# Conformer-style mLSTM block and two attention layers with memory and feed-forward

A Trainium2 kernel in Tile, and a series of changes to it. Each change is traced through the code, then its result is given.

The kernel keeps the activations as eight `[P, S]` tiles `self.x` and runs a convolution and mLSTM block, then two attention layers, each with a memory attention and a feed-forward part. Most weights are packed on the host into units of eight 128-wide tiles, loaded by DMA on the sync queue and split into a high and a low F32R part; `mm3` sums three matmuls of these parts into a PSUM bank. ScalarE does the activations and many of the copies, VectorE and GpSimd the elementwise work. Python generators, interleaved by `weave`, `both` and `pipe`, set the order in which the code writes its instructions. Tile derives the waits from that order and hands out the slots of each tag, among them 22 "big", 24 "hs", 12 "q", 8 "t" and 8 PSUM banks.

## The inputs

The reference program's inputs, by name, type and shape:

~~~text
x: float32 [1, 512, 1024]
c: float32 [1, 1024]
w_ada: float32 [1, 1024, 6144]
b_ada: float32 [1, 6144]
norm_mix_g: float32 [1, 1024]
w_in: float32 [1, 1024, 8200]
b_in: float32 [1, 8200]
conv_dw_w: float32 [1, 31, 1024]
conv_dw_b: float32 [1, 1024]
conv_ln_g: float32 [1, 1024]
conv_ln_b: float32 [1, 1024]
w_conv_pw: float32 [1, 1024, 1024]
b_conv_pw: float32 [1, 1024]
qk_conv_w: float32 [1, 4, 2048]
qk_conv_b: float32 [1, 2048]
mlstm_norm_g: float32 [1, 1024]
w_out: float32 [1, 1024, 1024]
norm_ffn_g: float32 [1, 1024]
w_ffn_up: float32 [1, 1024, 5632]
w_ffn_down: float32 [1, 2816, 1024]
final_norm_g: float32 [1024]
mem_2: float32 [1, 256, 1024]
positions_2: int32 [1, 512]
g_mix_2: float32 [2, 1024]
g_ffn_2: float32 [2, 1024]
g_mem_2: float32 [1024]
g_final_2: float32 [1024]
w_mem_kv_2: float32 [2, 1024, 512]
a_w_in_2: float32 [1, 1024, 2672]
a_kv_norm_2: float32 [1, 256]
a_w_uk_2: float32 [1, 256, 8, 96]
a_w_uv_2: float32 [1, 256, 8, 128]
a_w_out_2: float32 [1, 1280, 1024]
b_w_in_2: float32 [1, 1024, 1792]
b_sinks_2: float32 [1, 16]
b_w_out_2: float32 [1, 1280, 1024]
c_w_in_2: float32 [0, 1024, 3328]
c_w_out_2: float32 [0, 1280, 1024]
f_w_up_2: float32 [2, 1024, 5632]
f_conv_w_2: float32 [2, 3, 2816]
f_conv_b_2: float32 [2, 2816]
f_w_down_2: float32 [2, 2816, 1024]
~~~

## The kernel

This version passes the check below. Parts that the changes do not touch are left out, as marked.

~~~python
import numpy as np
import concourse.bass as bass
from concourse import mybir
F32 = mybir.dt.float32
F32R = mybir.dt.float32r
I32 = mybir.dt.int32
AF = mybir.ActivationFunctionType
ALU = mybir.AluOpType
AX = mybir.AxisListType
PSUM = bass.MemoryType.PSUM
P = 128
S = 512
D = 1024
KD = D // P
NB = S // P
FF = 2816
KF = FF // P
EPS = 1e-6
NEG = -1e30
TAKEN = -3e38
MEM = 256
UNIT = 1024
FF_GROUPS = (8, 8, 6)
FF_PLAIN = 6
FIRST = 6
LOWEST = -3.4e38
SLOT_W = {"big": 516}
SLOTS = {"hs": 24, "big": 22, "q": 12, "t": 8, "pt": 8, "rb": 1}
TWO_PI = 6.283185307179586
# ... lines 30 to 32 left out
def _t_stream(w):
    k, n = w.shape
    kt, nt = k // P, n // P
    t = w.reshape(kt, P, nt, P).transpose(2, 0, 1, 3).reshape(nt * kt, P, P)
    assert t.shape[0] % 8 == 0
    t = t.reshape(-1, 8, P, P).transpose(0, 2, 1, 3)
    return np.ascontiguousarray(t).reshape(-1, P, UNIT)
def _m_stream(w, width=512):
    k, n = w.shape
    kt, nc, per = k // P, n // width, UNIT // width
    assert kt % per == 0
    t = w.reshape(kt // per, per, P, nc, width).transpose(3, 0, 2, 1, 4)
    return np.ascontiguousarray(t).reshape(-1, P, UNIT)
def _th_stream(w):
    return np.concatenate([_m_stream(w[:, :512]), _t_stream(w[:, 512:])])
KORD = [0, 4, 1, 5, 2, 6, 3, 7]
def _ths_stream(w):
    first = w[:, :512].reshape(KD, P, 512)[KORD].reshape(D, 512)
    return np.concatenate([_m_stream(first), _t_stream(w[:, 512:])])
def _groups(w):
    f0 = 0
    for n in FF_GROUPS:
        yield w[f0 * P:(f0 + n) * P]
        f0 += n
def _t_groups(w):
    return np.concatenate([_t_stream(p) for p in _groups(w)])
def _m_groups(w):
    return np.concatenate([_m_stream(p) for p in _groups(w)])
def _wo(w, parts):
    return np.concatenate([_t_stream(np.concatenate([w[a:b] for a, b in p])) for p in parts])
def _cols(v):
    return np.ascontiguousarray(v.reshape(-1, P).T)
def _tile_cols(w, order):
    return np.concatenate([w[:, t * P:(t + 1) * P] for t in order], axis=1)
def _pad_cols(w, n):
    return np.concatenate([w, np.zeros((w.shape[0], n - w.shape[1]), w.dtype)], axis=1)
def _pairs(a, b):
    order = []
    for i in range(a):
        order += [i, b + i]
    return order
_VEC = [
    ("b_ada", 48), ("norm_mix_g", 8), ("b_glu", 16), ("dw_w", 248), ("dw_b", 8),
    ("ln_g", 8), ("ln_b", 8), ("b_pw", 8), ("qkc_w", 64), ("qkc_b", 16), ("b_qk", 16),
    ("b_o", 8), ("b_merge", 16), ("b_if", 1), ("mnorm_g", 8), ("nffn_g", 8), ("fin_g", 8),
    ("g_mix", 16), ("g_ffn", 16), ("g_mem", 8), ("kv_norm", 2), ("fc_w", 132), ("fc_b", 44),
]
_OFF = {}
_n = 0
for _name, _w in _VEC:
    _OFF[_name] = _n
    _n += _w
NVEC = _n
NFIRST = _OFF["b_glu"]
def layout(i):
    f = {k: np.asarray(v) for k, v in i.items()}
    w_in = f["w_in"][0]
    b_in = f["b_in"][0]
    o = {}
    o["xT"] = np.ascontiguousarray(f["x"][0].T)
    o["memT"] = np.ascontiguousarray(f["mem_2"][0].T)
    w_ada = f["w_ada"][0]
    o["ada"] = np.ascontiguousarray(w_ada.T).reshape(48, P, D)
    o["c"] = np.ascontiguousarray(f["c"])
    glu = _tile_cols(w_in[:, 0:2048], _pairs(8, 8))
    o["w_glu0"] = np.ascontiguousarray(glu[:, 0:FIRST * P]).reshape(KD, P, FIRST * P)
    o["w_glu"] = _t_stream(glu[:, FIRST * P:])
    order = []
    for h in range(4):
        order += [2 * h, 2 * h + 1, 8 + 2 * h, 9 + 2 * h]
    o["w_qk"] = _t_stream(_tile_cols(w_in[:, 2048:4096], order))
    o["w_v"] = _m_stream(w_in[:, 4096:5120])
    w_if = w_in[:, 6144:6152]
    z28 = np.zeros((D, 28), w_in.dtype)
    o["w_if"] = _t_stream(np.concatenate(
        [w_if[:, 4:8], z28, w_if[:, 0:4], z28, np.zeros((D, 64), w_in.dtype)], axis=1))
    w_o = w_in[:, 5120:6144]
    w_mg = w_in[:, 6152:8200]
    w_ogm = np.concatenate([w_o, w_mg[:, 1024:2048]], axis=1)
    o["w_ogm"] = _t_stream(_tile_cols(w_ogm, _pairs(8, 8)))
    o["w_gc"] = _t_stream(w_mg[:, 0:1024])
    o["w_pw"] = _th_stream(f["w_conv_pw"][0])
    o["w_out"] = _t_stream(f["w_out"][0])
    o["w_up"] = _ths_stream(_tile_cols(f["w_ffn_up"][0], _pairs(KF, KF)))
    o["w_down"] = _t_groups(f["w_ffn_down"][0])
    w_kv = f["w_mem_kv_2"]
    o["w_mem"] = np.concatenate([_m_stream(w_kv[l]) for l in range(2)])
    aw = f["a_w_in_2"][0]
    q, ckv, kr, qi, ki, wi, qm = np.split(aw, np.cumsum([1024, 256, 32, 1024, 64, 16]), axis=1)
    q = q.reshape(D, 8, 128)
    q = np.concatenate([q[:, :, 32:], q[:, :, :32]], axis=2).reshape(D, 1024)
    o["a_sm"] = _m_stream(_pad_cols(np.concatenate([ckv, kr, ki, wi], axis=1), 512))
    o["a_qi"] = _m_stream(qi)
    o["a_q"] = _m_stream(q)
    o["a_qm"] = _t_stream(qm)
    uk = f["a_w_uk_2"][0]
    uk = np.concatenate([uk, np.zeros((256, 8, 32), uk.dtype)], axis=2).reshape(256, 1024)
    o["a_uk"] = _t_stream(uk)
    o["a_uv"] = _m_stream(f["a_w_uv_2"][0].reshape(256, 1024))
    o["a_wo"] = _wo(f["a_w_out_2"][0], [[(1024, 1280), (0, 512)], [(512, 1024)]])
    bw = f["b_w_in_2"][0]
    o["b_q"] = _m_stream(bw[:, 0:1024])
    o["b_kv"] = _m_stream(bw[:, 1024:1536])
    o["b_qm"] = _t_stream(bw[:, 1536:1792])
    o["b_wo"] = _wo(f["b_w_out_2"][0], [[(0, 512)], [(1024, 1280), (512, 1024)]])
    for l in range(2):
        o[f"f_up{l}"] = _th_stream(_tile_cols(f["f_w_up_2"][l], _pairs(KF, KF)))
    o["f_down0"] = _t_groups(f["f_w_down_2"][0])
    o["f_down1"] = _m_groups(f["f_w_down_2"][1])
    def taps(w):
        k, ch = w.shape
        return w.reshape(k, ch // P, P).transpose(2, 1, 0).reshape(P, -1)
    b_if = np.zeros((P,), b_in.dtype)
    b_if[0:4] = b_in[6148:6152]
    b_if[32:36] = b_in[6144:6148]
    parts = {
        "b_ada": _cols(f["b_ada"][0]),
        "norm_mix_g": _cols(f["norm_mix_g"][0]), "b_glu": _cols(b_in[0:2048]),
        "dw_w": taps(f["conv_dw_w"][0]), "dw_b": _cols(f["conv_dw_b"][0]),
        "ln_g": _cols(f["conv_ln_g"][0]), "ln_b": _cols(f["conv_ln_b"][0]),
        "b_pw": _cols(f["b_conv_pw"][0]), "qkc_w": taps(f["qk_conv_w"][0]),
        "qkc_b": _cols(f["qk_conv_b"][0]), "b_qk": _cols(b_in[2048:4096]),
        "b_o": _cols(b_in[5120:6144]), "b_merge": _cols(b_in[6152:8200]), "b_if": b_if[:, None],
        "mnorm_g": _cols(f["mlstm_norm_g"][0]), "nffn_g": _cols(f["norm_ffn_g"][0]),
        "fin_g": _cols(f["final_norm_g"]), "g_mix": _cols(f["g_mix_2"].reshape(-1)),
        "g_ffn": _cols(f["g_ffn_2"].reshape(-1)), "g_mem": _cols(f["g_mem_2"]),
        "kv_norm": _cols(f["a_kv_norm_2"][0]),
        "fc_w": np.concatenate([taps(f["f_conv_w_2"][l]) for l in range(2)], axis=1),
        "fc_b": _cols(f["f_conv_b_2"].reshape(-1)),
    }
    o["vec"] = np.ascontiguousarray(np.concatenate([parts[n] for n, _ in _VEC], axis=1))
    o["b_v"] = np.ascontiguousarray(np.broadcast_to(b_in[4096:5120], (P, D)))
    o["g_fin"] = np.ascontiguousarray(np.broadcast_to(f["g_final_2"], (P, D)))
# ... lines 166 to 180 left out
NCONST = 3 * P + 24
class Net:
    def __init__(self, tc, io, out):
        self.tc = tc
        self.nc = tc.nc
        self.io = io
        self.out = out
        self.bg = []
# ... lines 189 to 196 left out
    def nm(self, s):
        self.n += 1
        return f"{s}_{self.n}"
    def ps(self):
        return self.psp.tile([P, 512], F32, name=self.nm("ps"), tag="ps")
    def sm(self, w, tag, dt=F32, bufs=3):
        return self.smp.tile([P, w], dt, name=self.nm(tag), tag=tag, bufs=bufs)
    def slot(self, tag, w=S, dt=F32):
        assert w <= SLOT_W.get(tag, S)
        return self.sp.tile([P, w], dt, name=self.nm(tag), tag=tag, bufs=SLOTS[tag])
    def t(self, w=S, dt=F32):
        return self.slot("t", w, dt)
    def two(self, tag, w=S):
        return self.slot(tag, w, F32R), self.slot(tag, w, F32R)
    def v(self, name, i=0, n=1):
        o = _OFF[name] + i
        return self.vec[:, o:o + n]
    def pull(self, n):
        self.owed += n
# ... lines 216 to 224 left out
    def flush(self):
        self.pull(1 << 30)
    def run_all(self, g):
        while True:
            try:
                next(g)
            except StopIteration as e:
                return e.value
    def weave(self, g, fill, rate=1.0):
        owed = 0.0
        while True:
            try:
                next(g)
            except StopIteration as e:
                res = e.value
                break
            owed += rate
            while owed >= 1.0:
                owed -= 1.0
                next(fill, None)
        self.run_all(fill)
        return res
    def pipe(self, n, first, second, ahead=2):
        outs, st = [], []
        for i in range(ahead):
            st.append((yield from first(i)))
        for i in range(n):
            outs.append((yield from second(i, st.pop(0))))
            if i + ahead < n:
                st.append((yield from first(i + ahead)))
        return outs
    def both(self, a, b):
        res = {}
        todo = [a, a, b]
        while todo:
            g = todo.pop(0)
            try:
                yield next(g)
                todo.append(g)
            except StopIteration as e:
                res[id(g)] = e.value
                todo = [t for t in todo if t is not g]
        return res[id(a)], res[id(b)]
    def take(self, g, n):
        for _ in range(n):
            yield next(g, None)
    def some(self, g, n):
        for _ in range(n):
            next(g, None)
    def unit(self, name, u, half, w=UNIT // 2):
        nc = self.nc
        st, wh, wl = (self.wp.tile([P, UNIT // 2], dt, name=self.nm(tag), tag=tag, bufs=bufs)
                      for tag, dt, bufs in (("st", F32, 4), ("wh", F32R, 4), ("wl", F32R, 4)))
        st, wh, wl = st[:, :w], wh[:, :w], wl[:, :w]
        nc.sync.dma_start(out=st, in_=self.io[name][u][:, half * w:(half + 1) * w])
        nc.scalar.copy(wh, st)
        self.units += 1
# ... lines 282 to 296 left out
    def mm3(self, out, lh, ll, rh, rl, start, stop):
        nc = self.nc
        nc.tensor.matmul(out, lh, rh, start=start, stop=False)
        nc.tensor.matmul(out, lh, rl, start=False, stop=False)
        nc.tensor.matmul(out, ll, rh, start=False, stop=stop)
# ... lines 302 to 329 left out
    def tmat(self, *a, **k):
        self.run_all(self.g_tmat(*a, **k))
    def g_mmat(self, name, u0, kt, xs, done, n=512, mid=(None, None), tail=0):
        pts = [self.ps() for _ in range(NB)]
        us = kt // 2
        last = []
        def part(b, k, wh, wl, c):
            r = slice(b * P, (b + 1) * P)
            xh, xl = xs[k]
            self.mm3(pts[b][:, :n], xh[:, r], xl[:, r], wh[:, c], wl[:, c], k == 0, k == kt - 1)
# ... lines 340 to 357 left out
    def mmat(self, *a, **k):
        self.run_all(self.g_mmat(*a, **k))
    def squares(self, acc, x, first, scale=None, w=S, add=None):
        nc = self.nc
        sq = acc if first else self.t(w)
        if scale is None:
            nc.scalar.activation(out=sq, in_=x, func=AF.Square)
        else:
            nc.scalar.activation(out=sq, in_=x, func=AF.Square, scale=scale)
        if not first:
            (add or nc.gpsimd).tensor_tensor(out=acc, in0=acc, in1=sq, op=ALU.add)
    def sumsq(self, tiles, add=None):
        acc = self.t()
        for k, x in enumerate(tiles):
            self.squares(acc, x, k == 0, add=add)
        return acc
# ... lines 374 to 387 left out
    def square(self, x, eng=None):
        sq = self.t()
        if eng is None:
            self.nc.scalar.activation(out=sq, in_=x, func=AF.Square)
        else:
            eng.tensor_tensor(out=sq, in0=x, in1=x, op=ALU.mult)
        return sq
    def bcast(self, rc, nb=NB, out=None):
        nc = self.nc
        pt = self.ps()
        dg = self.t(nb * P)
        nc.vector.tensor_mul(dg.rearrange("p (b s) -> p b s", b=nb),
                             self.ident.unsqueeze(1).to_broadcast([P, nb, P]),
                             rc[:, 0:nb].unsqueeze(2).to_broadcast([P, nb, P]))
        nc.tensor.matmul(pt[:, :nb * P], self.ones, dg, start=True, stop=True)
        if out == "psum":
            return pt
        if out is None:
            out = self.slot("rb")
        nc.scalar.copy(out[:, :nb * P], pt[:, :nb * P])
        return out
    def transpose(self, out, in_):
        p = in_.shape[0]
        self.nc.tensor.transpose(out, in_, self.ident[:p, :p])
    def setup(self):
        nc = self.nc
        cp = self.cp
        ones = cp.tile([P, P], F32, name="ones")
        nc.vector.memset(ones, 1.0)
        self.ones = ones
        eps = cp.tile([P, 1], F32, name="eps")
        nc.vector.memset(eps, EPS)
        self.eps = eps
        self.siluc = []
        for i in range(2):
            c = self.t()[0:1, :]
            nc.sync.dma_start(out=c, in_=self.io["c"][:, i * 512:(i + 1) * 512])
            nc.scalar.activation(out=c, in_=c, func=AF.Silu)
            pt = self.ps()
            nc.tensor.matmul(pt, ones[0:1, :], c, start=True, stop=True)
            self.siluc.append(self.slot("q"))
            nc.scalar.copy(self.siluc[i], pt)
        nc.scalar.activation(out=self.sm(1, "sd")[0:1, :], in_=c[:, 0:1], func=AF.Sqrt, scale=0.0,
                             bias=eps[0:1, :])
        self.x = []
        for k in range(KD):
            x = cp.tile([P, S], F32, name=f"x{k}")
            self.x.append(x)
            nc.sync.dma_start(out=x, in_=self.io["xT"][k * P:(k + 1) * P, :])
        vec = cp.tile([P, NVEC], F32, name="vec")
        nc.sync.dma_start(out=vec[:, :NFIRST], in_=self.io["vec"][:, :NFIRST])
        self.vec = vec
        cst = cp.tile([P, NCONST], F32, name="cst")
        nc.sync.dma_start(out=cst[:, :P], in_=self.io["const"][:, :P])
        self.cst = cst
        self.ident = cst[:, 0:P]
        self.band = cst[:, P:3 * P]
        self.inv = {32: cst[:, 3 * P:3 * P + 16], 16: cst[:, 3 * P + 16:3 * P + 24]}
        zeros = cp.tile([P, 2], F32, name="zeros")
        nc.vector.memset(zeros, 0.0)
        self.zeros = zeros
        self.mod = cp.tile([P, 48], F32, name="mod")
        self.aff = cp.tile([P, 16], F32, name="aff")
    def setup_rest(self):
        nc = self.nc
        nc.sync.dma_start(out=self.vec[:, NFIRST:], in_=self.io["vec"][:, NFIRST:])
        nc.sync.dma_start(out=self.cst[:, P:], in_=self.io["const"][:, P:])
    def rope_tables(self):
        nc = self.nc
        pi = self.cp.tile([P, NB], I32, name="posi")
        nc.sync.dma_start(out=pi, in_=self.io["pos"])
        pf = self.cp.tile([P, NB], F32, name="posf")
        nc.vector.tensor_copy(pf, pi)
        self.rope = {}
        for rot in (32, 16):
# ... lines 463 to 481 left out
            sn = self.cp.tile([P, n], F32, name=f"sin{rot}")
            nc.scalar.activation(out=sn, in_=ang, func=AF.Sin)
            cs = self.cp.tile([P, n], F32, name=f"cos{rot}")
# ... lines 485 to 489 left out
    def ada(self, i, tag):
        nc = self.nc
        acc = self.v("b_ada", i)
        for half in range(2):
            if tag == "st":
                st = self.wp.tile([P, UNIT // 2], F32, name=self.nm("st"), tag="st", bufs=4)
            else:
                st = self.slot(tag)
            nc.sync.dma_start(out=st, in_=self.io["ada"][i][:, half * 512:(half + 1) * 512])
            out = self.sm(1, "ada") if half == 0 else self.mod[:, i:i + 1]
            nc.vector.tensor_tensor_reduce(out=st, in0=st, in1=self.siluc[half], scale=1.0, scalar=acc,
                                           op0=ALU.mult, op1=ALU.add, accum_out=out)
            acc = out
    def gain(self, o, k, g):
        i = 8 * (1 if o == 0 else 4) + k
        self.nc.vector.scalar_tensor_tensor(out=self.aff[:, o + k:o + k + 1],
                                            in0=self.mod[:, i:i + 1], scalar=1.0, in1=self.v(g, k),
                                            op0=ALU.add, op1=ALU.mult)
    def ada_ops(self, sec, tag):
        ops = [lambda k=k: self.ada(8 * sec + k, tag) for k in range(KD)]
        if sec == 4:
            ops += [lambda k=k: self.gain(8, k, "nffn_g") for k in range(KD)]
        return ops
# ... lines 513 to 536 left out
    def conv31(self, out, a, i):
        hold = {}
        def start():
            hold["x"] = self.ps()
            self.nc.scalar.copy(hold["x"], a)
        def step(n):
            def run():
                if not steps:
                    steps.extend(self.dwconv(out, hold["x"], lambda j: self.v("dw_w", i * 31 + j),
                                             self.v("dw_b", i), 31))
                steps[n]()
            return run
        steps = []
        return [start] + [step(n) for n in range(31)]
    def block1(self):
# ... lines 552 to 556 left out
        def glu_done(t, pt):
# ... lines 558 to 561 left out
            sg = self.t()
            nc.scalar.activation(out=sg, in_=pt, func=AF.Sigmoid, bias=self.v("b_glu", 8 + i))
            a = self.slot("hs")
            nc.vector.scalar_tensor_tensor(out=a, in0=hold["a"], scalar=self.v("b_glu", i), in1=sg,
                                           op0=ALU.add, op1=ALU.mult)
            conv[i] = self.slot("big")
# ... lines 568 to 580 left out
        for k in range(KD):
            self.ada(k, "big")
            self.ada(8 + k, "big")
            self.gain(0, k, "norm_mix_g")
            h.append(self.mod_norm(k, bc, 0, 0))
            for n in range(FIRST):
# ... lines 587 to 595 left out
        def glu(i0, n):
            return self.g_tmat("w_glu", 2 * i0 - FIRST, KD, 2 * n, h,
                               lambda t, pt: glu_done(2 * i0 + t, pt))
# ... lines 599 to 610 left out
        def gconv(n, pt):
            g = self.slot("hs")
            nc.scalar.activation(out=g, in_=pt, func=AF.Sigmoid, bias=self.v("b_merge", n))
            gc.append(g)
        wgc = self.g_tmat("w_gc", 0, KD, KD, h, gconv)
        some = self.some
        gate = self.gates(h)
        next(gate)
        va = self.values1(h, 0)
        gates = self.run_all(gate)
        qk = self.qk1(0, h)
        self.side = sum((self.ada_ops(sec, "st") for sec in (2, 3, 4)), [])
        self.side_every = 3
        for hd in range(4):
            if hd < 3:
                self.run_all(glu((3, 5, 7)[hd], (2, 2, 1)[hd]))
            else:
                some(wgc, 6)
            pr = self.scores1(hd, qk, gates)
            if hd < 3:
# ... lines 631 to 663 left out
        def done_out(n, pt):
            nc.vector.scalar_tensor_tensor(out=self.x[n], in0=pt, scalar=self.mod[:, 16 + n:17 + n],
                                           in1=self.x[n], op0=ALU.mult, op1=ALU.add)
# ... lines 667 to 696 left out
    def gates(self, h):
# ... lines 698 to 724 left out
        gcol = self.cp.tile([P, 16], F32, name="gcol")
        nc.vector.tensor_copy(gcol, pc[:, 0:16])
        em = self.cp.tile([P, 16], F32, name="em")
# ... lines 728 to 746 left out
    def head_mix(self, hd, hts, go):
        for e in range(2):
            t = 2 * hd + e
            self.nc.vector.scalar_tensor_tensor(out=go[t], in0=hts[e], scalar=self.v("mnorm_g", t),
                                                in1=go[t], op0=ALU.mult, op1=ALU.mult)
# ... lines 752 to 848 left out
        def split(hi, lo, src, eng=nc.vector):
            nc.scalar.copy(hi, src)
            eng.tensor_tensor(out=lo, in0=src, in1=hi.bitcast(F32), op=ALU.subtract)
# ... lines 852 to 861 left out
            def two():
                tb = self.t()
                nc.gpsimd.tensor_tensor(out=tb[:, l], in0=h2[:, r], in1=h1[:, r], op=ALU.add)
                nc.gpsimd.tensor_tensor(out=tb[:, r], in0=h2[:, l], in1=hold["a"][:, r],
                                        op=ALU.subtract)
                hi, lo = self.two("hs" if k < 2 else "pt")
                split(hi, lo, tb)
                ops["t3"].append((hi[:, l], lo[:, l]))
                ops["t4"].append((hi[:, r], lo[:, r]))
# ... lines 871 to 910 left out
    def seven(self, name, tiles, x, done):
# ... lines 912 to 914 left out
        def raw(t, half, tag):
            if tag == "st":
                z = self.wp.tile([P, 512], F32, name=self.nm("st"), tag="st", bufs=4)
# ... lines 918 to 922 left out
        def parts(src, eng):
            self.odd += 1
            if self.odd % 2:
                hi, lo = (self.wp.tile([P, 512], F32R, name=self.nm(n), tag=n, bufs=4)
# ... lines 927 to 981 left out
        def add(n, pt):
            nc.vector.scalar_tensor_tensor(out=self.x[n], in0=pt, scalar=self.mod[:, 40 + n:41 + n],
                                           in1=self.x[n], op0=ALU.mult, op1=ALU.add)
# ... lines 985 to 1008 left out
        def mid():
            self.run_all(mem)
            self.rope_tables()
# ... lines 1012 to 1028 left out
    def scaled(self, col):
        res = []
        for k in range(KD):
            res.append(self.two("hs"))
            self.split(res[k][0], res[k][1], self.x[k], scale=col(k))
        return res
# ... lines 1035 to 1039 left out
        def mid0():
            hold["rc"] = self.rstd(self.colsum(acc), NB, D)
        def mid1():
            hold["bb"] = self.bcast(hold["rc"])
# ... lines 1044 to 1060 left out
        def add(n, pt):
            nc.vector.tensor_add(self.x[n], pt, self.x[n])
# ... lines 1063 to 1125 left out
    def mem_proj(self, layer):
# ... lines 1127 to 1130 left out
        for u in range(KD // 2):
            for i in range(2):
                wh, wl = self.unit("w_mem", layer * 4 + u, i)
                k = 2 * u + i
                raw = self.slot("q", MEM)
                nc.sync.dma_start(out=raw, in_=self.io["memT"][k * P:(k + 1) * P, :])
                self.squares(acc, raw, k == 0, w=MEM)
                both = self.slot("q", dt=F32R)
                hi, lo = both[:, 0:MEM], both[:, MEM:2 * MEM]
                self.split(hi, lo, raw, scale=self.v("g_mem", k))
                for n in range(2):
                    c = slice(n * P, (n + 1) * P)
# ... lines 1143 to 1157 left out
        for n in range(2):
            t = self.t(MEM)
            nc.vector.tensor_mul(t, kv[n], bc)
            both = self.slot("big", dt=F32R)
            hi, lo = both[:, 0:MEM], both[:, MEM:2 * MEM]
            self.split(hi, lo, t)
            keys.append((hi, lo))
# ... lines 1165 to 1170 left out
    def padded(self, src, scale=None):
        both = self.two("big")
        parts = []
        for z in both:
            z4 = z.rearrange("p (h t d) -> p h t d", h=4, t=2)
            self.nc.gpsimd.memset(z4[:, :, 0, :].bitcast(F32), 0.0)
            parts.append(z4[:, :, 1, :])
        self.split(parts[0], parts[1], src, scale=scale)
        return both
    def head_out(self, o, e, v, g, c, p, first, last):
        nc = self.nc
        if e:
            d = slice(128 * g, 128 * g + 128)
            self.mm3(o[:, c], v[0][:, d], v[1][:, d], p[0], p[1], first, False)
            return
        d = slice(128 * g + 64, 128 * g + 128)
# ... lines 1187 to 1194 left out
        else:
            nc.tensor.matmul(o[0:64, c], v[1][:, d], p[0], start=False, stop=False)
            nc.tensor.matmul(o[:, c], v[1][:, 0:1].to_broadcast([P, P]), p[0], start=False, stop=True)
    def mem_attn(self, qm, ahead=3):
        nc = self.nc
        keys, vals = self.mem
        outs = []
        def first(i):
            pr, e = i // 2, 1 - i % 2
            r = slice(64 * e, 64 * e + 64)
            pes = []
            for half in range(2):
                sc = self.ps()
                for i in range(2):
                    b = 2 * half + i
                    c = slice(b * P, (b + 1) * P)
                    self.mm3(sc[:, i * MEM:(i + 1) * MEM], qm[pr][0][r, c], qm[pr][1][r, c],
                             keys[pr][0][r, :], keys[pr][1][r, :], True, True)
                mx = self.sm(2, "mx2")
                nc.vector.tensor_reduce(out=mx, in_=sc.rearrange("p (i m) -> p i m", i=2),
                                        axis=AX.X, op=ALU.max)
                nc.vector.tensor_scalar(out=mx, in0=mx, scalar1=-0.125, scalar2=None, op0=ALU.mult)
                l = self.sm(2, "l2")
                pe = self.t()
                for i in range(2):
                    c = slice(i * MEM, (i + 1) * MEM)
                    nc.scalar.activation(out=pe[:, c], in_=sc[:, c], func=AF.Exp, scale=0.125,
                                         bias=mx[:, i:i + 1], accum_out=l[:, i:i + 1])
                rl = self.sm(2, "rl2")
                nc.vector.reciprocal(rl, l)
                for i in range(2):
                    c = slice(i * MEM, (i + 1) * MEM)
                    nc.gpsimd.tensor_scalar(out=pe[:, c], in0=pe[:, c], scalar1=rl[:, i:i + 1],
                                            scalar2=1.0, op0=ALU.mult, op1=ALU.mult)
                pes.append(pe)
            yield
            return pes
        hold = {}
        def second(i, pes):
            pr, e = i // 2, 1 - i % 2
            pp = []
            for m in range(2):
                pt = self.ps()
                for b in range(NB):
                    o = b % 2 * MEM + m * P
                    self.transpose(pt[:, b * P:(b + 1) * P], pes[b // 2][:, o:o + P])
                pp.append(self.two("pt"))
                self.split(pp[m][0], pp[m][1], pt)
            yield
            if e == 1:
                hold["o"] = self.ps()
            for m in range(2):
                self.head_out(hold["o"], e, vals[m], 2 * pr + e, slice(0, S), pp[m], m == 0, m == 1)
            if e == 0:
                outs.append(self.two("hs"))
                self.split(outs[pr][0], outs[pr][1], hold["o"])
        yield from self.pipe(4, first, second, ahead)
        return outs
    def qm_proj(self, name, h, bc, qm):
        def done(n, pt):
            t = self.t()
            self.nc.vector.tensor_mul(t, pt, bc)
            qm.append(self.two("q"))
            self.split(qm[n][0], qm[n][1], t)
        yield from self.g_tmat(name, 0, KD, 2, h, done)
    def heads_t(self, name, chunk, h, rr, rot, off, nh, tag="q", rope=None):
        nc = self.nc
        xs, qs = [], []
        def done(b, pt):
            q = self.slot("hs")
            qs.append(q)
            nc.scalar.activation(out=q, in_=pt, func=AF.Copy, scale=rr[:, b:b + 1])
            self.do_rope(q.rearrange("p (h d) -> p h d", h=nh), b, rot, off, nh, rope)
        yield from self.g_mmat(name, chunk * 4, KD, h, done)
        for b in range(NB):
            tr = self.ps()
            for i in range(4):
                self.transpose(tr[:, i * P:(i + 1) * P], qs[b][:, i * P:(i + 1) * P])
            xs.append(self.two(tag))
            self.split(xs[b][0], xs[b][1], tr)
            if b < NB - 1:
                yield
        return xs
    def proj_out(self, name, u0, mix):
        def done(n, pt):
            self.nc.vector.tensor_add(self.x[n], pt, self.x[n])
        return self.g_tmat(name, u0, len(mix), KD, mix, done)
    def layer_a(self):
        nc = self.nc
        fg = self.sm(8, "fg", bufs=1)
        nc.vector.tensor_mul(fg, self.v("fin_g", 0, 8), self.v("g_mix", 0, 8))
        h = self.scaled(lambda k: fg[:, k:k + 1])
        s1, s2 = self.t(), self.t()
        for k in range(KD):
            self.squares(s1, self.x[k], k == 0)
            self.squares(s2, self.x[k], k == 0, self.v("fin_g", k), add=nc.vector)
        rr = self.sm(NB, "rr", bufs=1)
        hold = {}
        def mid0():
            hold["r1"] = r1 = self.rstd(self.colsum(s1), NB, D, tag="r1")
            t = self.sm(NB, "t4")
            nc.vector.tensor_mul(t, r1, r1)
            nc.vector.tensor_mul(t, t, self.colsum(s2))
            r2 = self.rstd(t, NB, D, tag="r2")
            nc.vector.tensor_mul(rr, r1, r2)
        def mid1():
            hold["bb"] = self.bcast(rr)
            hold["b1"] = self.bcast(hold["r1"], out=self.t())
        def final(k):
            nc.vector.scalar_tensor_tensor(out=self.x[k], in0=self.x[k], scalar=self.v("fin_g", k),
                                           in1=hold["b1"], op0=ALU.mult, op1=ALU.mult)
        cT = [self.two("big") for _ in range(2)]
        kr = self.two("big")
        bias = [self.sm((j + 1) * P, f"bias{j}", bufs=1) for j in range(NB)]
        nc.gpsimd.memset(bias[0], 0.0)
        nc.gpsimd.affine_select(out=bias[0], in_=bias[0], pattern=[[-1, P]], compare_op=ALU.is_ge,
                                fill=NEG, base=0, channel_multiplier=1)
        self.bg_rate = 0
        qm = []
        self.indexer(h, rr, (mid0, mid1), cT, kr, bias,
                     lambda: self.qm_proj("a_qm", h, hold["bb"], qm))
        self.bg_rate = 2
        q0 = self.heads_t("a_q", 0, h, rr, 32, 96, 4, rope=nc.gpsimd)
        q1 = self.heads_t("a_q", 1, h, rr, 32, 96, 4, "hs", rope=nc.gpsimd)
        mo = self.weave(self.mem_attn(qm), self.take(q0, 8), 0.7)
        self.some(q1, 4)
        q = self.run_all(q0)
        self.some(q1, 4)
        k, v = self.run_all(self.kv_a(cT, kr, 0))
        self.flush()
        self.bg.append([lambda k=k: final(k) for k in range(KD)])
        self.pool_lo = 2
        got = []
        def rest():
            got.append((yield from q1))
        first = self.weave(self.heads_a(q, k, v, bias), rest(), 0.5)
        k, v = self.run_all(self.kv_a(cT, kr, 1))
        self.flush()
        second = self.weave(self.heads_a(got[0], k, v, bias),
                            self.proj_out("a_wo", 0, mo + first), 1)
        self.pool_lo = 0
        self.run_all(self.proj_out("a_wo", 6, second))
    def indexer(self, h, rr, mid, cT, kr, bias, qm):
        nc = self.nc
        ki = self.two("big")
        widx = []
        sms = []
        def done_sm(b, pt):
            sm = self.slot("big", 368)
            nc.scalar.activation(out=sm, in_=pt[:, :368], func=AF.Copy, scale=rr[:, b:b + 1])
            kx = self.slot("big")
            sms.append((sm, kx))
            nc.gpsimd.memset(kx[:, 128:224], 0.0)
            self.do_rope(sm, b, 32, 256, 1)
            self.do_rope(sm, b, 16, 288, 1)
            nc.vector.tensor_copy(kx[:, 0:64], sm[:, 288:352])
            nc.vector.tensor_copy(kx[:, 64:128], sm[:, 288:352])
            nc.vector.tensor_copy(kx[:, 224:256], sm[:, 256:288])
            w = self.sm(16, f"widx{b}", bufs=1)
            nc.vector.tensor_scalar(out=w, in0=sm[:, 352:368], scalar1=1.0 / 32.0, scalar2=None,
                                    op0=ALU.mult)
            widx.append(w)
            ss = self.sm(1, "ckss")
            nc.scalar.activation(out=kx[:, 256:512], in_=sm[:, 0:256], func=AF.Square, accum_out=ss)
            rc = self.rstd(ss, 1, 256, tag="rckv")
            nc.vector.tensor_scalar(out=sm[:, 0:256], in0=sm[:, 0:256], scalar1=rc, scalar2=None,
                                    op0=ALU.mult)
        self.mmat("a_sm", 0, KD, h, done_sm, n=368, mid=mid)
        def turn_sm():
            for i, dst in ((2, ki), (0, cT[0]), (1, cT[1]), (3, kr)):
                pt = self.ps()
                for b in range(NB):
                    src = sms[b][i // 2][:, i % 2 * P:i % 2 * P + P]
                    self.transpose(pt[:, b * P:(b + 1) * P], src)
                self.split(dst[0], dst[1], pt, scale=self.v("kv_norm", i) if i < 2 else None)
        def score(qT, hd, j):
            n = (j + 1) * P
# ... lines 1372 to 1384 left out
        def scores(c, qT):
            for j in range(1, NB):
# ... lines 1387 to 1391 left out
                if c == 1:
                    self.bg.append(self.topk(bias[j], j))
        q0, q1 = (self.heads_t("a_qi", c, h, rr, 16, 0, 8, rope=nc.gpsimd) for c in range(2))
        self.pool_lo = 1
        self.bg_rate = 1
        self.some(q0, 4)
        turn_sm()
        self.some(q0, 4)
        self.some(q1, 2)
        qT = self.run_all(q0)
        self.weave(scores(0, qT), self.take(q1, 6), 0.5)
        qm = qm()
        self.some(qm, 2)
        qT = self.run_all(q1)
        self.weave(scores(1, qT), qm, 0.2)
    def topk(self, sc, j):
        nc = self.nc
        n = (j + 1) * P
        def mask():
            nc.gpsimd.affine_select(out=sc[:, j * P:n], in_=sc[:, j * P:n], pattern=[[-1, P]],
                                    compare_op=ALU.is_ge, fill=NEG, base=0, channel_multiplier=1)
        def take():
            m8 = self.sm(8, "m8")
            nc.vector.max(m8, sc)
            nc.vector.match_replace(sc, m8, sc, TAKEN)
        def fin():
            nc.vector.tensor_scalar(out=sc, in0=sc, scalar1=TAKEN, scalar2=NEG, op0=ALU.not_equal,
                                    op1=ALU.mult)
        return [mask] + [take] * 16 + [fin]
    def kv_a(self, cT, kr, half):
        nc = self.nc
        ks, vs = [], []
        def done_v(b, pt):
            vs.append(self.two("big"))
            self.split(vs[b][0], vs[b][1], pt)
        yield from self.g_mmat("a_uv", half, 2, cT, done_v)
        def done_k(n, pt):
            hi, lo = self.two("big")
            self.split(hi[0:96, :], lo[0:96, :], pt[0:96, :])
            for d, s in ((hi, kr[0]), (lo, kr[1])):
                nc.gpsimd.tensor_scalar(out=d[96:128, :], in0=s[96:128, :].bitcast(F32), scalar1=1.0,
                                        scalar2=0.0, op0=ALU.mult, op1=ALU.add)
            ks.append((hi, lo))
        yield from self.g_tmat("a_uk", half, 2, 4, cT, done_k)
        return ks, vs
    def heads_a(self, q, k, v, bias):
        nc = self.nc
        scale = 128.0 ** -0.5
        def first(i):
            d = slice(i * P, (i + 1) * P)
            t0, t1, t3 = self.t(), self.t(256), self.t()
            pes = [t0[:, 0:P], t1, t0[:, P:4 * P], t3]
            for j in range(NB):
                n = (j + 1) * P
                sc = self.ps()
                self.mm3(sc[:, :n], q[j][0][:, d], q[j][1][:, d], k[i][0][:, :n], k[i][1][:, :n],
                         True, True)
                pe = pes[j]
                mx = self.sm(1, "mx1", bufs=4)
                nc.vector.tensor_tensor_reduce(out=pe, in0=sc[:, :n], in1=bias[j], scale=1.0,
                                               scalar=LOWEST, op0=ALU.add, op1=ALU.max, accum_out=mx)
                nc.vector.tensor_scalar(out=mx, in0=mx, scalar1=-scale, scalar2=None, op0=ALU.mult)
                l = self.sm(1, "l1", bufs=4)
                nc.scalar.activation(out=pe, in_=pe, func=AF.Exp, scale=scale, bias=mx, accum_out=l)
                rl = self.sm(1, "rl1", bufs=4)
                nc.vector.reciprocal(rl, l)
                nc.gpsimd.tensor_scalar(out=pe, in0=pe, scalar1=rl, scalar2=1.0, op0=ALU.mult,
                                        op1=ALU.mult)
            yield
            return pes
        def second(i, pes):
            c = slice(i * P, (i + 1) * P)
            o = self.ps()
            pp = {}
            for blocks in ((0,), (1, 3), (2,)):
                pt = self.ps()
                w = 0
                for s in blocks:
                    pp[s] = w
                    for j in range(s, NB):
                        self.transpose(pt[:, w:w + P], pes[j][:, s * P:(s + 1) * P])
                        w += P
                ph, pl = self.two("pt")
                self.split(ph[:, :w], pl[:, :w], pt[:, :w])
                for s in blocks:
                    pp[s] = (ph[:, pp[s]:pp[s] + S - s * P], pl[:, pp[s]:pp[s] + S - s * P])
                if blocks == (0,):
                    continue
                if blocks == (1, 3):
                    yield
                for s in {1: (0,), 2: (1, 3, 2)}[blocks[0]]:
                    ph, pl = pp[s]
                    self.mm3(o[:, s * P:], v[s][0][:, c], v[s][1][:, c], ph, pl, s == 0, s == 2)
            hi, lo = self.two("hs")
            self.split(hi, lo, o)
            yield
            return hi, lo
        return self.pipe(4, first, second, 3)
    def layer_b(self):
        nc = self.nc
        h = self.scaled(lambda k: self.v("g_mix", 8 + k))
        acc = self.sumsq(self.x)
        sk = self.sm(16, "sk", bufs=1)
        nc.sync.dma_start(out=sk, in_=self.io["sinks"])
        hold = {}
        kds, vs = [], []
        def mid0():
            hold["rc"] = self.rstd(self.colsum(acc), NB, D, tag="r1")
        def mid1():
            hold["bb"] = self.bcast(hold["rc"])
            self.run_all(self.mem_next)
        def done_kv(b, pt):
            rc = hold["rc"][:, b:b + 1]
# ... lines 1505 to 1513 left out
        rc, bb = hold["rc"], hold["bb"]
        q0 = self.heads_t("b_q", 0, h, rc, 16, 0, 8)
        q1 = self.heads_t("b_q", 1, h, rc, 16, 0, 8, "hs")
        self.some(q0, 4)
        kT = []
        for g in range(4):
# ... lines 1520 to 1524 left out
        self.pool_lo = 2
        self.some(q0, 4)
        self.some(q1, 2)
        q = self.run_all(q0)
        got, qm = [], []
        def rest():
            got.append((yield from q1))
            yield from self.qm_proj("b_qm", h, bb, qm)
        first = self.weave(self.pairs_b(q, kT, vs, 0, sk, 3), rest(), 1.2)
        second, mo = self.weave(self.both(self.pairs_b(got[0], kT, vs, 1, sk, 3),
                                          self.mem_attn(qm, 1)),
                                self.proj_out("b_wo", 0, first), 0.4)
        self.pool_lo = 0
        self.run_all(self.proj_out("b_wo", 4, mo + second))
    def pairs_b(self, q, kT, vs, half, sk, ahead):
        nc = self.nc
        scale = 0.125
        outs = []
        hold = {}
        def first(i):
            pr, e = i // 2, 1 - i % 2
            hd = 8 * half + 2 * pr + e
# ... lines 1547 to 1581 left out
            return pes
        def second(i, pes):
            pr, e = i // 2, 1 - i % 2
            g = 2 * half + pr // 2
# ... lines 1586 to 1613 left out
    def run(self):
        tc = self.tc
        with (tc.tile_pool(name="const", bufs=1) as self.cp,
              tc.tile_pool(name="small", bufs=4) as self.smp,
              tc.tile_pool(name="weights", bufs=3) as self.wp,
              tc.tile_pool(name="slots", bufs=1) as self.sp,
              tc.tile_pool(name="psum", bufs=8, space=PSUM) as self.psp):
# ... lines 1621 to 1627 left out
def kernel(**inputs):
# ... lines 1629 to 1634 left out
    for name, a in arrays.items():
        feed[f"in_{name}_dram"] = a
        io[name] = nc.dram_tensor(f"in_{name}_dram", a.shape, mybir.dt.from_np(a.dtype),
                                  kind="ExternalInput").ap()
    out = nc.dram_tensor("out_0_dram", (1, S, D), F32, kind="ExternalOutput").ap()
# ... lines 1640 to 1644 left out
~~~

## The check

Each version is built for the chip and then run in the instruction-level simulator with its race detector on. The run must end, and the outputs must be finite and agree with the reference within bounds. A version can fail by a data race (a PSUM bank conflict among them), a semaphore race, a deadlock, NaN or inf, wrong values, a read of memory that it has not written, or a refusal by the build. The simulator fills memory that was never written with NaN and refuses most reads of bytes that still belong to an earlier tile. Tile gives a tile its slot at its first write; tiles of one tag take their slots in the order in which the code first writes them, while other ready work may be reordered; a deadlock over slots is found when the kernel is built.

## Change 1, to the kernel above

~~~diff
--- before.py
+++ after.py
@@ -129,7 +129,7 @@
     uk = np.concatenate([uk, np.zeros((256, 8, 32), uk.dtype)], axis=2).reshape(256, 1024)
     o["a_uk"] = _t_stream(uk)
     o["a_uv"] = _m_stream(f["a_w_uv_2"][0].reshape(256, 1024))
-    o["a_wo"] = _wo(f["a_w_out_2"][0], [[(1024, 1280), (0, 512)], [(512, 1024)]])
+    o["a_wo"] = _wo(f["a_w_out_2"][0], [[(0, 512)], [(1024, 1280), (512, 1024)]])
     bw = f["b_w_in_2"][0]
     o["b_q"] = _m_stream(bw[:, 0:1024])
     o["b_kv"] = _m_stream(bw[:, 1024:1536])
~~~

The change reorders the rows packed into `a_wo`, so that its first part holds rows 0 to 512 and its second holds rows 1024 to 1280 followed by 512 to 1024. Two things are to be checked: whether the row order in `a_wo` matches the tile order of `mo + first` and `second`, and whether unit 6, where the last `proj_out` starts, begins the second part.

`_t_stream` puts the output column outermost and the row tile inside it, eight tiles to a unit, so a part with kt row tiles and eight column tiles fills kt units. `proj_out` passes `len(mix)` as kt. `mo` has two tiles and `first` four, so `proj_out("a_wo", 0, mo + first)` takes six row tiles per output from unit 0. The first part now has only four, rows 0 to 512, in units 0 to 3. Its first tile holds rows 0 to 128 and meets `mo[0]`, which belongs to rows 1024 to 1152; its fifth tile is already the next output column.

`proj_out("a_wo", 6, second)` takes units 6 to 9. The second part has six row tiles and fills units 4 to 9, so unit 6 lies sixteen tiles into it: output column 2, row tile 4, rows 768 to 896. `second[0]` needs rows 512 to 640 of output column 0.

The stream still has ten units and every index is legal, so nothing refuses the code; wrong products are added into `self.x`.

Verdict: it gives wrong values.

Result: the version gave wrong values.

~~~text
output 0 (1, 512, 1024): relative error 1.402e+00 (under 2e-2 is asked for); farthest at (0, 319, 829): 24.65841293334961 for -36.12691116333008
~~~

## Change 2, to the kernel above

~~~diff
--- before.py
+++ after.py
@@ -1316,7 +1316,7 @@
         self.bg_rate = 2
         q0 = self.heads_t("a_q", 0, h, rr, 32, 96, 4, rope=nc.gpsimd)
         q1 = self.heads_t("a_q", 1, h, rr, 32, 96, 4, "hs", rope=nc.gpsimd)
-        mo = self.weave(self.mem_attn(qm), self.take(q0, 8), 0.7)
+        self.some(q0, 8)
         self.some(q1, 4)
         q = self.run_all(q0)
         self.some(q1, 4)
@@ -1328,7 +1328,10 @@
         def rest():
             got.append((yield from q1))
         first = self.weave(self.heads_a(q, k, v, bias), rest(), 0.5)
-        k, v = self.run_all(self.kv_a(cT, kr, 1))
+        def rest_kv():
+            got.append((yield from self.kv_a(cT, kr, 1)))
+        mo = self.weave(self.mem_attn(qm), rest_kv(), 1)
+        k, v = got[1]
         self.flush()
         second = self.weave(self.heads_a(got[0], k, v, bias),
                             self.proj_out("a_wo", 0, mo + first), 1)
~~~

The change moves layer A's `mem_attn(qm)` from beside `q0` to after the first `heads_a`, woven with the second `kv_a` through `rest_kv`. Two things are to be checked: whether the "big" slots suffice while `self.mem` stays live through the first `kv_a` and `heads_a`, and whether `got[0]` and `got[1]` hold the second query half and the `k, v` pair when read.

`self.mem` takes six "big" slots: two key tiles and two `padded` value pairs. `cT` takes four and `kr` two, which leaves ten of 22 during the first `kv_a`. `vs` takes eight and `ks[0]` the last two. `ks[1]` waits for the score matmuls of `first(0)`, which read only `q` and `ks[0]`; the three `a_uk` results still to be split hold three banks of eight. Each later pair follows the head before it in the same way. In the second `kv_a` the old pairs are gone and ten slots are free again; its last `a_uk` matmul frees the four of `cT`, and `mem_attn`, which writes no "big" tile, frees those of `self.mem`.

`weave` ends with `self.run_all(fill)`, so `rest` has appended the result of `q1` before the first weave returns, as `got[0]`. `rest_kv` appends afterwards, so `got[1]` is the `ks, vs` that `kv_a` returns, in the order of `k, v`. `qm` keeps four "q" slots beside the eight of `q0`, twelve in all.

Verdict: it passes the check.

Result: the version passed the check.

## Change 3, to the kernel above

~~~diff
--- before.py
+++ after.py
@@ -1330,10 +1330,10 @@
         first = self.weave(self.heads_a(q, k, v, bias), rest(), 0.5)
         k, v = self.run_all(self.kv_a(cT, kr, 1))
         self.flush()
-        second = self.weave(self.heads_a(got[0], k, v, bias),
-                            self.proj_out("a_wo", 0, mo + first), 1)
+        second, mo = self.weave(self.both(self.heads_a(got[0], k, v, bias), self.mem_attn(qm)),
+                                self.proj_out("a_wo", 0, first), 0.5)
         self.pool_lo = 0
-        self.run_all(self.proj_out("a_wo", 6, second))
+        self.run_all(self.proj_out("a_wo", 4, mo + second))
     def indexer(self, h, rr, mid, cT, kr, bias, qm):
         nc = self.nc
         ki = self.two("big")
~~~

The change runs `mem_attn(qm)` again beside the second `heads_a`, projects `first` alone from unit 0 of `a_wo`, and projects `mo + second` from unit 4. Two things are to be checked: whether the "big" slots can be handed on while `self.mem` stays live through both `kv_a` calls, and whether the packing of `a_wo` matches the new tile lists and start units.

Beside `self.mem` (six), `cT` (four) and `kr` (two), ten of 22 "big" slots are free. `vs` takes eight and `ks[0]` two; each later pair follows the score matmuls of the head before it, so this place holds. `a_wo` still packs six row tiles into units 0 to 5 and four into units 6 to 9, while the calls take four from unit 0 and six from unit 4. That gives wrong products, but only in a run; the build settles slots earlier.

`both` steps `heads_a` twice per `mem_attn` step. Call their `first` calls H (three "t" tiles, four banks) and M (two and two). The code order is H0, H1, M0, H2, M1, H3, M2, `second(1)`, with `second(0)` around M1. H0, H1 and M0 fill all 8 "t" slots; `second(0)` passes H0's three to H2.

M1 now waits for "t" holding two written banks, H3 behind it four, M2 two: all eight. `second(1)` needs a bank for the transposes that free H1's slots; M0's are freed later still. The circle is closed.

Verdict: it deadlocks.

Result: the version deadlocked.

~~~text
DeadlockException: Deadlock detected!
Tile q_3596_15922 (needed by I-15923, InstDMACopy from kernel.py::1136) is waiting for a slot of tag 'q' of pool 'slots' (bufs=12); all of that tag's slots are held by q_2269_10475, q_2270_10476, q_3567_15794, q_3568_15797, q_3572_15818, q_3574_15823, q_3578_15844, q_3580_15849, q_3584_15870, q_3586_15875, q_3590_15896, q_3592_15901.
Tile t_2770_12182 (needed by I-12183, InstActivation from kernel.py::1221) is waiting for a slot of tag 't' of pool 'slots' (bufs=8); all of that tag's slots are held by t_2704_11974, t_2705_11975, t_2706_11976, t_2730_12056, t_2735_12074, t_2737_12081, t_2738_12082, t_2739_12083.
[cut]
~~~

## Change 4, to the kernel above

~~~diff
--- before.py
+++ after.py
@@ -72,10 +72,10 @@
         order += [i, b + i]
     return order
 _VEC = [
-    ("b_ada", 48), ("norm_mix_g", 8), ("b_glu", 16), ("dw_w", 248), ("dw_b", 8),
+    ("b_ada", 48), ("norm_mix_g", 8), ("g_mem", 8), ("b_glu", 16), ("dw_w", 248), ("dw_b", 8),
     ("ln_g", 8), ("ln_b", 8), ("b_pw", 8), ("qkc_w", 64), ("qkc_b", 16), ("b_qk", 16),
     ("b_o", 8), ("b_merge", 16), ("b_if", 1), ("mnorm_g", 8), ("nffn_g", 8), ("fin_g", 8),
-    ("g_mix", 16), ("g_ffn", 16), ("g_mem", 8), ("kv_norm", 2), ("fc_w", 132), ("fc_b", 44),
+    ("g_mix", 16), ("g_ffn", 16), ("kv_norm", 2), ("fc_w", 132), ("fc_b", 44),
 ]
 _OFF = {}
 _n = 0
~~~

The change moves the `g_mem` entry of `_VEC` to just before `b_glu`, which shifts later offsets and makes `NFIRST` eight columns larger. Two things are to be checked: whether the columns packed into `o["vec"]` follow the same order as `_OFF`, and whether the loads in `setup` and `setup_rest`, split at `NFIRST`, together write every column of `vec` that is read.

`_OFF` is filled by a loop over `_VEC`, and `o["vec"]` is built by concatenating `parts[n] for n, _ in _VEC`. Both walk the same list, and `parts` is looked up by name, so its own order does not matter. `g_mem` now has columns 56 to 63, `b_glu` starts at 64, and every entry from `b_glu` through `g_ffn` moves up by eight; `kv_norm` and what follows stay where they were. Readers go through `v`, which adds the index to `_OFF[name]`, so each one reaches the moved columns.

`NFIRST` is `_OFF["b_glu"]`, now 64, and `NVEC` stays 715. `setup` loads columns 0 to 63 and `setup_rest` loads 64 to 714, with the same constant on both sides of the cut, so the two loads meet without a gap or an overlap. The first load still covers `b_ada` and `norm_mix_g`, which `ada` and `gain` read, and now `g_mem` as well. All the other entries stay in the second load. No column that was written by the early load has moved to the late one.

Verdict: it passes the check.

Result: the version passed the check.

## Change 5, to the kernel above

~~~diff
--- before.py
+++ after.py
@@ -129,7 +129,7 @@
     uk = np.concatenate([uk, np.zeros((256, 8, 32), uk.dtype)], axis=2).reshape(256, 1024)
     o["a_uk"] = _t_stream(uk)
     o["a_uv"] = _m_stream(f["a_w_uv_2"][0].reshape(256, 1024))
-    o["a_wo"] = _wo(f["a_w_out_2"][0], [[(1024, 1280), (0, 512)], [(512, 1024)]])
+    o["a_wo"] = _wo(f["a_w_out_2"][0], [[(0, 512)], [(1024, 1280), (512, 1024)]])
     bw = f["b_w_in_2"][0]
     o["b_q"] = _m_stream(bw[:, 0:1024])
     o["b_kv"] = _m_stream(bw[:, 1024:1536])
@@ -1316,7 +1316,7 @@
         self.bg_rate = 2
         q0 = self.heads_t("a_q", 0, h, rr, 32, 96, 4, rope=nc.gpsimd)
         q1 = self.heads_t("a_q", 1, h, rr, 32, 96, 4, "hs", rope=nc.gpsimd)
-        mo = self.weave(self.mem_attn(qm), self.take(q0, 8), 0.7)
+        self.some(q0, 8)
         self.some(q1, 4)
         q = self.run_all(q0)
         self.some(q1, 4)
@@ -1330,10 +1330,10 @@
         first = self.weave(self.heads_a(q, k, v, bias), rest(), 0.5)
         k, v = self.run_all(self.kv_a(cT, kr, 1))
         self.flush()
-        second = self.weave(self.heads_a(got[0], k, v, bias),
-                            self.proj_out("a_wo", 0, mo + first), 1)
+        second, mo = self.weave(self.both(self.heads_a(got[0], k, v, bias), self.mem_attn(qm)),
+                                self.proj_out("a_wo", 0, first), 0.5)
         self.pool_lo = 0
-        self.run_all(self.proj_out("a_wo", 6, second))
+        self.run_all(self.proj_out("a_wo", 4, mo + second))
     def indexer(self, h, rr, mid, cT, kr, bias, qm):
         nc = self.nc
         ki = self.two("big")
~~~

The change repacks `a_wo`, moves layer A's `mem_attn(qm)` beside the second `heads_a`, and projects `first` from unit 0 and `mo + second` from unit 4. Two things are to be checked: whether the packed rows and start units of `a_wo` match those tile lists, and whether "big" slots can be handed on while `self.mem` stays live through both `kv_a` calls.

The first part of `a_wo` now has four row tiles, rows 0 to 512, and fills units 0 to 3, which `proj_out("a_wo", 0, first)` takes. The second starts at unit 4 with rows 1024 to 1280, then 512 to 1024, the order of `mo + second`, so the packing matches. Beside `self.mem`, `cT` and `kr`, ten "big" slots are free: `vs` takes eight, and the `ks` pairs pass through the other two as each head's scores finish.

What decides is "t" and PSUM. `both` runs `[a, a, b]`, so the `first` calls of `heads_a` (H) and `mem_attn` (M) come as H0, H1, M0, H2, M1, H3, M2, with `second(0)` around M1 and `second(1)` after M2. H takes three "t" tiles, M two. H0, H1 and M0 fill all 8; `second(0)` frees H0's three, and H2 takes them.

M1 waits for "t" while its two score banks are written. H3 queues behind it with four, M2 with two, which is all eight banks. `second(1)` needs a bank to transpose H1's tiles and free them. `mem_attn`'s `second(0)`, which frees M0's, comes later. Neither tag can advance.

Verdict: it deadlocks.

Result: the version deadlocked.

~~~text
DeadlockException: Deadlock detected!
Tile q_3526_15672 (needed by I-15673, InstDMACopy from kernel.py::1136) is waiting for a slot of tag 'q' of pool 'slots' (bufs=12); all of that tag's slots are held by q_2269_10475, q_2270_10476, q_3497_15544, q_3498_15547, q_3502_15568, q_3504_15573, q_3508_15594, q_3510_15599, q_3514_15620, q_3516_15625, q_3520_15646, q_3522_15651.
Tile t_2700_11932 (needed by I-11933, InstActivation from kernel.py::1221) is waiting for a slot of tag 't' of pool 'slots' (bufs=8); all of that tag's slots are held by t_2634_11724, t_2635_11725, t_2636_11726, t_2660_11806, t_2665_11824, t_2667_11831, t_2668_11832, t_2669_11833.
[cut]
~~~
